# A change to a kernel

A Trainium2 kernel in raw Bass. Each change is traced through the code before it is run; then its result is given, and at the end why.

## The inputs

From the reference program:

~~~python
D_MODEL = 1024
BATCH = 1
SEQ = 512
DEPTH = 1
CHUNK = 64
MIX_WIDTH = D_MODEL
LRU_WIDTH = MIX_WIDTH // 2
ATT_WIDTH = MIX_WIDTH - LRU_WIDTH
LRU_BLOCKS = 8
LRU_BLOCK_W = LRU_WIDTH // LRU_BLOCKS
CONV_W = 4
LRU_C = 8.0
ATT_HEADS = 8
ATT_HEAD_DIM = ATT_WIDTH // ATT_HEADS
Q_BLOCK = 128
D_FF = -(-8 * D_MODEL // (3 * 256)) * 256
IN_COLS = 2 * LRU_WIDTH + 3 * ATT_WIDTH
EPS = 1e-6
GRID_W = 64
HEAD_DIM = 64
NA_HEADS = 8
NA_KH_MAX = 8
NA_KW = 16
NA_QBLK = 16
NA_BAND = 2 * NA_KW
NA_W = NA_HEADS * HEAD_DIM
GQA_HEADS = 8
GQA_KV_HEADS = 2
GQA_QBLK = 128
ROPE_THETA = 10000.0
GQA_Q_W = GQA_HEADS * HEAD_DIM
GQA_KV_W = GQA_KV_HEADS * HEAD_DIM
MEM_TOKENS = 256
MEM_HEADS = 4
MEM_HEAD_DIM = 128
MEM_W = MEM_HEADS * MEM_HEAD_DIM
N_BRANCH = 3
BRANCH_WIDTH = 512
GATE_W = N_BRANCH * D_MODEL
IN_W = 3 * NA_W + GQA_Q_W + 2 * GQA_KV_W + MEM_W + GATE_W
N_EXPERTS = 16
EC_CAPACITY_FACTOR = 2
D_FF_EXPERT = 1024
LN_EPS = 1e-5
RMS_EPS = 1e-6
NEG_INF = -1e30
def setup_inputs(seed=0):
    out = dict(first_inputs(seed))
    for name, value in second_inputs(seed + 1).items():
        if name != "x":
            out[name + "_2"] = value
    return out
def setup_inputs(seed=0):
    import zlib
    import numpy as np
    out = dict(_drawn_inputs(seed))
    spreads = {}
    factors = {'b_rg': 8.0,
     'b_ig': 8.0,
     'b_gate_2': 8.0,
     'na_rpb_2': 28.167,
     'gqa_q_gain_2': 8.0,
     'gqa_k_gain_2': 8.0,
     'ln2_b_2': 2.751}
    for name, (base, spread) in spreads.items():
        noise = np.random.default_rng([zlib.crc32(name.encode()), seed]).standard_normal(out[name].shape)
        drawn = base * np.exp(spread * noise) if base else spread * noise
        out[name] = __import__('jax').numpy.asarray(drawn.astype(out[name].dtype))
    for name, factor in factors.items():
        out[name] = (out[name] * factor).astype(out[name].dtype)
    return out
~~~

## The kernel

This version passes the check below. Parts that the changes do not touch are left out, as marked.

~~~python
from contextlib import ExitStack
import numpy as np
import concourse.bass as bass
from concourse import mybir
P = 128
S = 512
D = 1024
KT = D // P
TT = S // P
UC = 256
DFF = 2816
E = 16
CAP = 64
DFE = 1024
M = 256
QE = 4
RS = 13
# ... lines 18 to 21 left out
ALPHA = 2.0 ** 0.25
# ... lines 23 to 28 left out
AX = mybir.AxisListType.X
# ... lines 30 to 37 left out
    def __init__(self, kind, counts, after=None, kw=None, dst=None, src=None,
                 u=None, w=None, c0=0, K=KT, mode=None, evac=None, nt=S, row0=0, who=(), r0=0,
                 dh=None, dl=None, nf=0, T=TT, k0=0, cols=UC, scale=None, perm=False, f32=False, const=1.0, n0=0,
                 d=0, grow=None, rows=None,
                 att=None, h=0, half=0, n=0, hs=(), qt=(), nkt=(), a=None):
        self.kind, self.counts, self.after, self.kw, self.dst, self.src = kind, counts, after, kw, dst, src
        self.u, self.w, self.c0, self.K, self.mode, self.evac = u, w, c0, K, mode, evac
        self.nt, self.row0, self.who, self.r0 = nt, row0, who, r0
        self.dh, self.dl, self.nf, self.T, self.scale = dh, dl, nf, T, scale
        self.perm, self.f32, self.const, self.n0 = perm, f32, const, n0
        self.d, self.grow, self.rows = d, grow, rows
        self.k0, self.cols = k0, cols
# ... lines 50 to 53 left out
    at = {}
    for st in plan:
        st.at = dict(at)
# ... lines 57 to 60 left out
def build(nc, x, w_in, w_out, w_ffn_in, w_ffn_out, mem, w_in2, w_memkv, w_branch, w_out2, w_router,
# ... lines 62 to 64 left out
    def at(name, kb, shape, dt=F32):
        return nc.alloc_sbuf_tensor_at(name, shape, dt, offset=base + int(kb * 1024), align_bytes=32)
    def sem(name):
        return ctx.enter_context(nc.semaphore(name))
# ... lines 69 to 99 left out
    RAW = at("RAW", R0, [P, 2, KT * UC])
    RING = [at(f"RING{i}", kb, [P, 2048]) for i, kb in enumerate((*(R0 + 8 * i for i in range(8)), 181.5, 189.5, 197.5, 56, 16))]
    ONCE = {n: [at(f"ONCE{n}{h}", kb, [P, 1024]) for h, kb in enumerate(kbs)]
# ... lines 103 to 119 left out
    LNC = at("LNC", 180.9375, [P, 2, KT])
    GT = [at(f"GT{i}", kb, [P, 2, 2, S]) for i, kb in enumerate((72, 88, R0 + 40))]
    MG = at("MG", R0 + 48, [P, KT, S])
    X = at("X", 160.5, [P, TT, D])
# ... lines 124 to 127 left out
    ST = at("ST", 181, [P, 128])
# ... lines 129 to 138 left out
    SLOT = at("SLOT", 0.5625, [P, TT, E])
    CHO = at("CHO", 1, [P, 2, TT, E], F32R)
    CSUM = at("CSUM", 1.5, [P, 2, TT, E])
# ... lines 142 to 145 left out
    OHT = at("OHT", 4, [P, TT, QE * CAP], F32R)
    XS = [at(f"XS{i}", kb, [P, KT, QE, CAP]) for i, kb in enumerate((8, 48))]
    SS = at("SS", 24, [P, 2, S], F32R)
    HT = at("HT", 28, [P, 2, KT, P])
    SG = at("SG", 36, [P, DFE])
    YHM = at("YHM", 40, [P, D], F32R)
    YLM = at("YLM", 44, [P, D], F32R)
    Y7 = at("Y7", 48, [P, D])
    IOTA = at("IOTA", 205.5, [P, S])
    GCOL = at("GCOL", 180.8125, [P, E // 2])
    ICOL = at("ICOL", 180.875, [P, E // 2])
# ... lines 157 to 163 stand in the diff
    ROW7 = at("ROW7", 36, [P, D])
    AF = at("AF", 12, [32, 256])
    VAL = at("VAL", 14, [32, CAP])
    VSW = at("VSW", 14.25, [32, CAP])
    VMX = at("VMX", 14.5, [32, CAP])
    WR = at("WR", 34.25, [P, KT, 32])
    LGT = at("LGT", 15.5, [P, TT, E])
    X2H = at("X2H", 64, [P, TT, D], F32R)
    X2L = at("X2L", 80, [P, TT, D], F32R)
    ps = [ctx.enter_context(nc.psum_tensor(f"bank{i}", [P, 512], F32)) for i in range(8)]
    LIN, SB, TR, PV = ps[0:3], ps[3:5], ps[5:7], ps[7]
    TXB = [TR[0], TR[1], SB[0], SB[1]]
    ident = CST[:, C_ID:C_ID + P]
    ROWS = CST[0:16, C_LT:C_LT + 256]
    wr_rows = CST[:, C_NEG:C_NEG + KT * E].rearrange("p (k e) -> p k e", e=E)
    TX8 = [TR[0], TR[1], SB[0], SB[1], LIN[1], LIN[2], LIN[0], TR[0]]
# ... lines 180 to 182 left out
    raw_in = [sem(f"raw_in{i}") for i in range(2)]
    names = """w_hi w_lo res evA evD act_hi act_lo tx_ps tx_hi tx_lo ms sd rc nrm conv gmm sig ysm w0_hi w0_lo
               lexp lgl lt lm2 lsq lin lrec ysq yhi ylo grown qk mx e_ab p tr ptA ptD pv o rope rxn rope_p
               ms_hi ms_lo saved band0 band1 x2h x2l lgp lgs afp af top ixp rtok cols colg rcp pn ohi t1A t1D wrp xt_ps xtA xtD lgc lg2 sq ass rat lrs asq arc fms fsd fnr ftn""".split()
    names.extend(["rms_q", "rsd_q"])
    s = {n: sem(n) for n in names}
    x_in = [sem(f"x_in{t}") for t in range(TT)]
    consts_in, vec_in, mem_in, rows_in, b48_in, xre_in, out_in, bd_in, bd0, moe_in = (
        sem(n) for n in "consts_in vec_in mem_in rows_in b48_in xre_in out_in bd_in bd0 moe_in".split())
    xd = nc.dram_tensor("x_saved", (S, D), F32, kind="Internal").ap().rearrange("(t p) d -> p t d", p=P)
    win_rpb = nc.dram_tensor("win_rpb", (16, 120, 48), F32, kind="Internal").ap()
    win_in = sem("win_in")
    rows2_in = sem("rows2_in")
    wr_in = sem("wr_in")
    lnc_in = sem("lnc_in")
    gfin_in = sem("gfin_in")
    late_in = sem("late_in")
    def wait(e, name, values, less=0):
# ... lines 201 to 211 left out
    def unit(w, c0, K, mode, evac, dst=None, src="x", nt=S, row0=0, k0=0, split=0, **kw):
# ... lines 213 to 243 left out
    def in_parts(*args, parts, **kw):
        made = []
        def part(i):
# ... lines 247 to 254 left out
    def tx(src, dh, dl, nf, T, scale=None, perm=False, f32=False, const=1.0, **kw):
# ... lines 256 to 259 left out
    def rms(src, dst, d, grow=None, **kw):
# ... lines 261 to 309 left out
    rms(X, XN, D, ready=x_in)
    tx(XN, XH, XL, KT, TT, scale=V_GMIX, feeds="x", by_token=True)
# ... lines 312 to 351 left out
    def halves(part):
# ... lines 353 to 365 left out
    rms(X, XN, D, after=plan[-1])
    memv(0)()
    tx(XN, XH, XL, KT, TT, scale=V_GFFN, feeds="x")
# ... lines 369 to 439 left out
    tx(GQT, QG, None, 4, TT, f32=True, const=0.125, loose=True)
# ... lines 441 to 493 left out
    class Chain:
        def __init__(self, e, name):
            self.e, self.s, self.n = e, sem(name), 0
        def link(self, ins):
            ins.then_inc(self.s, 1)
            self.n += 1
            self.e.wait_ge(self.s, self.n)
# ... lines 501 to 506 left out
    def pieces(a, b):
        bank = TR[b][:, :].rearrange("p (k q) -> p k q", k=2)
# ... lines 509 to 545 left out
    def features(a):
# ... lines 547 to 553 left out
        if a.att == "gqa":
            q = slice(a.half * P, a.half * P + P)
            return PV[:, 0:P], hi[:, a.h, q], lo[:, a.h, q]
        hi, lo = (v[:, a.h, :].rearrange("p (r b c) -> p b c r", r=8, b=4)[:, a.half] for v in (hi, lo))
        return PV[:, 0:P].rearrange("p (c r) -> p c r", c=16), hi, lo
# ... lines 559 to 562 left out
    def rotate(engine, link, t, two, i, factors, op):
        xn = rope_views()[0]
        for n, col in enumerate(factors):
# ... lines 566 to 571 left out
        return engine.tensor_tensor(kk[:, :, i::2], two[:, 0, 8:10], two[:, 1, 8:10], op)
    QUADS = E // QE
    ring_in = [sem(f"ring_in{i}") for i in range(RS)]
    once_in = {n: sem(f"once_in{n}") for n in ONCE}
    used_half = sem("used_half")
    row1_ps, spread1, row_ps, spread, resid, whole = (sem(n) for n in "row1_ps spread1 row_ps spread resid whole".split())
# ... lines 578 to 585 stand in the diff
    order = [(kind, g, c) for kind, g in todo for c in range(16 if kind == "G" else 8)]
    chunks = len(order)
    done_at = {(kind, g): n + 1 for n, (kind, g, c) in enumerate(order)}
    ringed = [n for n in range(chunks) if n not in ONCE]
# ... lines 590 to 603 stand in the diff
            if kind == "G":
                return gu_v[:, 8 * (2 * g + c % 2) + c // 2, :]
            return dn_v[:, (2 * g + c % 2) * 4 + c // 2, :]
        def load(n):
            src, r = source(n), ring_place(n)
            if r is not None:
                sp.dma_start(RING[r % RS][:, :], src).then_inc(ring_in[r % RS], 16)
                return
            for h in range(2):
                if n == AFTER_LOGITS and h:
                    sp.wait_ge(s["lg2"], 1)
                sp.dma_start(ONCE[n][h][:, :], src[:, 1024 * h:1024 * h + 1024]).then_inc(once_in[n], 16)
        wait(sp, "pv", total)
        for r in (2, 3, 4, 8, 9, 10):
            load(ringed[r])
        wait(sp, "ms_hi", total)
        wait(sp, "ms_lo", total)
        for r in (5, 6, 7):
            load(ringed[r])
        wait(sp, "w_lo", total)
        for r in (0, 1):
            load(ringed[r])
        wait(sp, "res", total)
        for n in (*ringed[RS - 2:RS], 15, 34, 38, AFTER_LOGITS):
            load(n)
        sp.wait_ge(s["x2l"], TT)
        sp.wait_ge(s["xt_ps"], KT)
        for n in IN_X:
            load(n)
        def slot_free(n):
            sp.wait_ge(used, ringed[ring_place(n) - RS] + 1)
        for n in range(0, HALVED, 2):
            for h in range(2):
                sp.wait_ge(*((used, n + 2) if h else (used_half, n // 2 + 1)))
                for r in (RS + n, RS + n + 1):
                    src, c = source(ringed[r]), slice(1024 * h, 1024 * h + 1024)
                    sp.dma_start(RING[r % RS][:, c], src[:, c]).then_inc(ring_in[r % RS], 16)
# ... lines 641 to 654 stand in the diff
        sp.wait_ge(out_in, 16 * TT)
        sp.wait_ge(rows_out, 32)
    def experts_pool(pool, link):
        pool.wait_ge(gth, KT)
        pool.dma_start(ROWS[:, :], rows[1:5].rearrange("i (k c) -> (i k) c", c=256)).then_inc(rows2_in, 16)
        pool.wait_ge(gth, KT * QUADS)
        for t in range(TT):
            link(nc.gpsimd.tensor_tensor(RES[:, t, :], X2H[:, t, :].bitcast(F32), X2L[:, t, :].bitcast(F32),
# ... lines 663 to 669 left out
        for t in range(TT):
            pool.wait_ge(s["x2h"], TT + t + 1)
            nc.gpsimd.tensor_tensor(X2L[:, t, :], X[:, t, :], X2H[:, t, :].bitcast(F32),
                                    ALU.subtract).then_inc(s["x2l"], 1)
        pool.wait_ge(spread, 4)
        for t in range(TT):
            pool.wait_ge(s["ftn"], t + 1)
            nc.gpsimd.tensor_tensor(X[:, t, :], X[:, t, :], LN2R[:, 1, :], ALU.add).then_inc(s["fnr"], 1)
        pool.wait_ge(s["ftn"], TT + 1)
        nc.gpsimd.tensor_tensor(ROW6[:, :], ROW6[:, :], LN2R[:, 1, :], ALU.add).then_inc(s["fnr"], 1)
        def chosen_rows(row, j):
            pool.indirect_dma_start(out[0], bass.IndirectOffsetOnAxis(ap=IDX[:, j:j + 1], axis=0), row[:, :], None,
                                    bounds_check=S - 1, oob_is_err=False).then_inc(rows_out, 16)
        pool.wait_ge(dup, 1)
        pool.wait_ge(s["fnr"], TT + 1)
# ... lines 685 to 691 stand in the diff
        act.preload_act_table_set("exp_and_others")
        wait(act, "pv", total)
        act.dma_start(IOTA[:, :], consts[:, C_IOTA:C_IOTA + S]).then_inc(moe_in, 16)
        act.wait_ge(lnc_in, 32)
        for k in range(0, KT, 2):
            act.wait_ge(s["xt_ps"], k + 1)
            A(X2T[:, k, :], TX8[k][:, :], ACT.Identity, scale=LNC[:, 0, k:k + 1],
              bias=LNC[:, 1, k:k + 1]).then_inc(s["xtA"], 1)
        act.wait_ge(s["lgp"], 1)
        A(LGP[:, :], PV[:, :], ACT.Copy).then_inc(s["lgc"], 1)
        act.wait_ge(s["lgs"], 1)
        A(LGT[:, :, :], LGT[:, :, :], ACT.Exp).then_inc(s["afp"], 1)
        for t in range(EARLY, TT):
# ... lines 705 to 708 left out
            A(X2H[:, t, :], X[:, t, :], ACT.Copy).then_inc(s["x2h"], 1)
        act.wait_ge(s["af"], 1)
        A(RTOK[:, :, 1:1 + E], LGT[:, :, :], ACT.Copy).then_inc(s["rtok"], 1)
        for c in (0, 33):
            A(RTOK[:, :, c:c + 1], CST[:, C_TC:C_TC + TT].unsqueeze(2), ACT.Copy).then_inc(s["rtok"], 1)
        A(LTR[:, :], CST[:, C_LT:C_LT + P], ACT.Identity, scale=-1.0,
          bias=CST[:, C_ONE:C_ONE + 1]).then_inc(s["rtok"], 1)
        A(ONR[:, :], ones, ACT.Copy).then_inc(s["rtok"], 1)
        def outputs(g):
# ... lines 718 to 728 stand in the diff
              scale=ALPHA).then_inc(spread1, 1)
        def rows_spread(q):
            act.wait_ge(row_ps, q + 1)
            A(LN2R[:, q // 2, 512 * (q % 2):512 * (q % 2) + 512], TR[1][:, :], ACT.Copy).then_inc(spread, 1)
        def root(n):
            act.wait_ge(s["fms"], n + 1)
            A(ST[:, S_STD[n]:S_STD[n] + 1], ST[:, S_MEAN[n] + 1:S_MEAN[n] + 2], ACT.Sqrt,
              bias=CST[:, C_EPS5:C_EPS5 + 1]).then_inc(s["fsd"], 1)
        def scaled(n):
            act.wait_ge(fct, n + 1)
            rows = X[:, n, :] if n < TT else ROW6[:, :]
            A(rows, rows, ACT.Copy, scale=ST[:, S_REC[n]:S_REC[n] + 1]).then_inc(s["ftn"], 1)
        def tokens(p, batches):
            for d in (2 * j + i for j in batches for i in range(2)):
                act.wait_ge(gth, KT * p + d + 1)
                bank = SB[d % 2][:, 0:QE * CAP]
                A(XS[p % 2][:, d, :, :], bank.rearrange("p (e c) -> p e c", e=QE), ACT.Identity,
                  scale=LNC[:, 0, d:d + 1], bias=LNC[:, 1, d:d + 1]).then_inc(xsc, 1)
# ... lines 747 to 752 left out
        def hidden(g):
            for i in range(2):
                act.wait_ge(tp, 2 * g + i + 1)
                bank = (LIN if g == LAST else TR)[i]
                A(HT[:, g % 2, 4 * i:4 * i + 4, :], bank[:, :].rearrange("p (f s) -> p f s", s=P),
                  ACT.Copy).then_inc(hc, 1)
        tokens(0, range(4))
        for kind, g in todo:
            if kind == "D":
# ... lines 762 to 766 left out
                if g < LAST:
                    act.wait_ge(used, done_at["D", g])
# ... lines 769 to 777 left out
            if g == LAST - 1:
                for t in range(TT):
                    act.wait_ge(whole, t + 1)
                    A(X2H[:, t, :], X[:, t, :], ACT.Copy).then_inc(s["x2h"], 1)
# ... lines 782 to 798 left out
    def experts_dve(dve, chain):
        V, link = nc.vector, chain.link
# ... lines 801 to 824 left out
        V.tensor_reduce(THR[:, :], VMX[:, :], AX, ALU.min).then_inc(s["top"], 1)
# ... lines 826 to 843 left out
        def slot_columns(p):
            dve.wait_ge(s["cols"], p + 1)
# ... lines 846 to 857 left out
        def outputs(g):
            for h in range(2):
                dve.wait_ge(yh, 2 * g + h + 1)
                c = slice(512 * h, 512 * h + 512)
                V.scalar_tensor_tensor(YLM[:, c], YB[g][h][:, :], GCOL[:, g:g + 1],
                                       YHM[:, c].bitcast(F32), ALU.mult, ALU.subtract).then_inc(yl, 1)
        def accumulate(g, k):
            dve.wait_ge(sct, 8 * g + k + 1)
            xs = X[:, k // 2, 512 * (k % 2):512 * (k % 2) + 512]
            if g == 0:
                V.tensor_copy(xs, TR[k % 2][:, :]).then_inc(acc, 1)
            else:
                V.tensor_tensor(xs, TR[k % 2][:, :], xs, ALU.add).then_inc(acc, 1)
# ... lines 871 to 875 left out
        def slots_of(g):
            V.tensor_scalar(SS[:, g % 2, :], IOTA[:, :], ICOL[:, g:g + 1], None, ALU.is_equal).then_inc(ssr, 1)
        def same_tokens():
            dve.wait_ge(ids, 1)
            V.memset(TWICE[:, :], 0.0)
            for j in range(2):
# ... lines 882 to 899 stand in the diff
        def deviation(n):
            dve.wait_ge(s["fsd"], n + 1)
            return V.reciprocal(ST[:, S_REC[n]:S_REC[n] + 1], ST[:, S_STD[n]:S_STD[n] + 1])
        def token_moments(t):
            moments(t, [X[:, t, 512 * h:512 * h + 512] for h in range(2)])
        def token_centred(t):
            link(centred(t, X[:, t, :], X[:, t, :], LN2R[:, 0, :]))
            deviation(t).then_inc(fct, 1)
        for idx, (kind, x) in enumerate(todo):
            if kind == "G":
# ... lines 910 to 919 left out
                if x == LAST:
                    dve.wait_ge(spread, 4)
                    dve.wait_ge(s["x2h"], 2 * TT)
                    dve.wait_ge(s["x2l"], 2 * TT)
# ... lines 924 to 931 left out
            elif x < LAST:
# ... lines 933 to 941 left out
                if x == LAST - 1:
                    dve.wait_ge(fsc, 1)
                    moments(TT, [SB[h][:, :] for h in range(2)])
                    for h in range(2):
                        c = slice(512 * h, 512 * h + 512)
                        ins = centred(TT, ROW6[:, c], SB[h][:, :], LN2R[:, 0, c])
                    link(ins)
# ... lines 949 to 958 stand in the diff
            c = slice(512 * h, 512 * h + 512)
            V.scalar_tensor_tensor(ROW7[:, c], ROW7[:, c], ST[:, S_REC[TT + 1]:S_REC[TT + 1] + 1], LN2R[:, 1, c],
                                   ALU.mult, ALU.add).then_inc(row7, 1)
    def experts_pe(pe):
        T = nc.tensor
        for name in ("o", "p", "ptA", "ptD", "tx_hi", "tx_lo"):
# ... lines 965 to 1000 left out
        pe.wait_ge(s["x2h"], 1)
# ... lines 1002 to 1004 left out
        T.transpose(LIN[1][:, 0:E], THR[0:E, :].to_broadcast([E, P]), ident[0:E, 0:E]).then_inc(s["ixp"], 1)
# ... lines 1006 to 1019 left out
        pe.wait_ge(s["x2l"], TT)
        def gather(p, d):
            if d == 0:
                pe.wait_ge(oht, 2 * p + 1)
                if p:
                    pe.wait_ge(yl, max(2, 2 * (2 * p - 2)))
# ... lines 1026 to 1034 left out
        def columns(p, scattered):
            if scattered:
                pe.wait_ge(acc, scattered)
            for j in range(2):
                for t in range(TT):
                    ins = T.matmul(TR[1][:, 34 * j:34 * j + 34], OHT[:, t, P * j:P * j + P], RTOK[:, t, :],
                                   start=t == 0, stop=t == TT - 1)
            ins.then_inc(s["cols"], 1)
        def scatter(g, k):
            t, c = slice(k // 2 * P, k // 2 * P + P), slice(512 * (k % 2), 512 * (k % 2) + 512)
            if k == 0:
                pe.wait_ge(yh, 2 * g + 2)
                pe.wait_ge(yl, 2 * g + 2)
# ... lines 1048 to 1051 left out
                pe.wait_ge(acc, 8 * g + k - 1)
            T.matmul(TR[k % 2][:, :], SS[:, g % 2, t], YHM[:, c], start=True, stop=False)
            T.matmul(TR[k % 2][:, :], SS[:, g % 2, t], YLM[:, c], start=False, stop=True).then_inc(sct, 1)
        def slot_ids():
            pe.wait_ge(s["colg"], QUADS)
            pe.wait_ge(xsc, KT * QUADS)
            pe.wait_ge(yl, 2 * (LAST - 2))
# ... lines 1059 to 1082 stand in the diff
                pe.wait_ge(acc, scattered)
            banks = LIN if g == LAST else TR
            for f in range(KT):
                c = slice(f // 2 * 2 * P + f % 2, f // 2 * 2 * P + 2 * P, 2)
                ins = T.transpose(banks[f // 4][:, f % 4 * P:f % 4 * P + P], SG[:, c], ident)
                if f % 4 == 3:
                    ins.then_inc(tp, 1)
        def spread_row(bank, first, landed):
            for h in range(2):
                r = first + h
                ins = T.matmul(bank[:, 256 * h:256 * h + 256], ident[0:16, r:r + 1].to_broadcast([16, P]), ROWS[:, :],
                               start=True, stop=True)
            ins.then_inc(landed, 1)
        def landed(n):
            r = ring_place(n)
            if r is None:
                pe.wait_ge(once_in[n], 32)
            elif n < chunks - 2:
                pe.wait_ge(ring_in[r % RS], 16 * (r // RS + 1 + (r >= RS and r % RS < HALVED)))
        def gate_up(g, c, n):
# ... lines 1103 to 1105 left out
            for b in range(4):
                if c == 1 and g:
# ... lines 1108 to 1111 left out
                    else:
                        pe.wait_ge(hm, 2 * g + b - 3)
                        if g % 2 == 0:
                            pe.wait_ge(yl, 2 * g + b - 3)
                T.matmul(GU[b][0:CAP, :], XS[p % 2][:, k, e, :], weight(n - 1, 512 * b), start=k == 0, stop=k == KT - 1)
                ins = T.matmul(GU[b][CAP:P, :], XS[p % 2][:, k, e + 1, :], weight(n, 512 * b),
# ... lines 1118 to 1121 left out
        def down(g, c, n):
            r = c // 2
            if r == 0:
                pe.wait_ge(hc, 2 * g + 2)
                if g == LAST - 1:
                    pe.wait_ge(hm, 2 * LAST + 2)
                elif g % 2:
                    pe.wait_ge(hm, 2 * g + 2)
                elif g:
# ... lines 1131 to 1143 stand in the diff
            if n < chunks - 1:
                ins.then_inc(used, 2)
        for d in range(2):
            gather(0, d)
        scattered = 0
        for n, (kind, x, c) in enumerate(order):
            if c == 0:
# ... lines 1151 to 1154 left out
            if (kind, x) == ("D", 1) and c == 6:
# ... lines 1156 to 1163 left out
            if c % 2:
# ... lines 1165 to 1170 left out
                if kind == "D" and x % 2 == 0 and 0 < x < LAST - 1 and c == 7:
                    pe.wait_ge(hc, 2 * x + 4)
                    columns(x // 2 + 1, 8 * scattered)
                if (kind, x) == ("D", LAST - 3) and c in (1, 5):
                    for h in range(2):
                        if c == 1:
                            pe.wait_ge(rows2_in, 16)
                            pe.wait_ge(su, 2 * LAST - 2)
                        else:
                            pe.wait_ge(spread1, h + 1)
                        spread_row(LIN[h], 4 * (c // 4) + 2 * h, row1_ps)
# ... lines 1182 to 1192 stand in the diff
                        pe.wait_ge(spread, q)
                    else:
                        pe.wait_ge(acc, 8 * scattered)
                        pe.wait_ge(hc, 2 * LAST)
                    spread_row(TR[1], 8 + 2 * q, row_ps)
                if prev and prev[0] == "D" and prev[1] < LAST - 1 and c < 7:
                    if c == 1:
                        pe.wait_ge(hc, 4 * (prev[1] // 2 + 1))
                    for k in ((0, 1, 2), (3, 4, 5), (6, 7))[c // 2]:
                        scatter(prev[1], k)
                    scattered = prev[1] + 1
# ... lines 1204 to 1214 stand in the diff
    def _(sp):
        for t in range(TT):
            sp.dma_start(X[:, t, :], xv[t]).then_inc(x_in[t], 16)
        for st in plan:
            if st.kind == "unit":
                u, K = st.u, st.K
                if u >= 2:
                    sp.wait_ge(s["w_lo"], u - 1)
                if u == 1:
                    sp.wait_ge(raw_in[0], 32)
                dst = RAW[:, u % 2, :K * st.cols].rearrange("p (k c) -> p k c", c=st.cols)
                if st.evac == "ffn":
                    for g in range(2):
                        src = st.w[:, g * DFF + st.c0:g * DFF + st.c0 + P].rearrange("(k p) c -> p k c", p=P)
                        sp.dma_start(dst[:, :, g * P:g * P + P], src).then_inc(raw_in[u % 2], 16)
                else:
                    src = st.w[st.row0:st.row0 + K * P, st.c0:st.c0 + st.cols].rearrange("(k p) c -> p k c", p=P)
                    for h in range(2):
                        kk = slice(h * K // 2, (h + 1) * K // 2)
                        sp.dma_start(dst[:, kk, :], src[:, kk, :]).then_inc(raw_in[u % 2], 16)
                if u == 1:
                    sp.dma_start(MEMT[:, :, :], mem[0].rearrange("(t p) d -> p t d", p=P)).then_inc(mem_in, 16)
                    for a, b in ((C_LT, C_ONE), (C_COS, C_N1)):
                        sp.dma_start(CST[:, a:b], consts[:, a:b]).then_inc(late_in, 16)
# ... lines 1239 to 1241 left out
    def _(pool):
# ... lines 1243 to 1261 left out
        for st in plan:
# ... lines 1263 to 1271 left out
            elif st.kind == "band":
                wait(pool, "evA", st.at)
                wait(pool, "evD", st.at)
                cols = slice(256 * st.half, 256 * st.half + 256)
                bs = (0, 8, 24, 32)[st.h]
                for b in range(2):
                    for a in range(2):
                        pool.dma_start(VB[(2 * b + a) * 32:(2 * b + a) * 32 + 32, st.h, :, cols],
                                       VN[a * 64 + bs:a * 64 + bs + 32, b::2, cols]).then_inc(s[f"band{st.half}"], 16)
# ... lines 1281 to 1287 left out
            elif st is router:
                pool.wait_ge(s["wrp"], 1)
                for t in range(TT):
                    if t == EARLY:
                        pool.wait_ge(s["af"], 1)
                    pool.wait_ge(s["x2h"], t + 1)
                    nc.gpsimd.tensor_tensor(X2L[:, t, :], X[:, t, :], X2H[:, t, :].bitcast(F32),
                                            ALU.subtract).then_inc(s["x2l"], 1)
# ... lines 1296 to 1310 left out
    def _(act):
        chain = Chain(act, "act_chain")
        link = chain.link
        A = nc.scalar.activation
# ... lines 1315 to 1320 left out
        def split_hi(u):
# ... lines 1322 to 1328 left out
            if u == 0:
                A(WH[:, 0, :n // 2], RAW[:, 0, :n // 2], ACT.Copy).then_inc(s["w0_hi"], 1)
                return
            A(WH[:, u % 2, :n], RAW[:, u % 2, :n], ACT.Copy).then_inc(s["w_hi"], 1)
        def evacuate(st, now):
# ... lines 1334 to 1339 left out
            for r in now.now:
                n, who = st.r0 + r, st.who[r]
                bank = LIN[lin_of[n]]
                if st.evac == "ffn" and r == 1:
                    act.wait_ge(s["evD"], res_shares[n][1])
                    f = st.kw["f"]
                    A(AH[:, f, :], FP[:, f % 2, :], ACT.Copy).then_inc(s["act_hi"], 1)
# ... lines 1347 to 1386 left out
        for st in plan:
# ... lines 1388 to 1393 left out
            elif k == "tx":
                for f in range(st.nf):
                    act.wait_ge(s["tx_ps"], st.n0 + f + 1)
                    src, dst = TXB[(st.n0 + f) % 4][:, :st.T * P], st.dh[:, f, :]
                    if "by_token" in st.kw:
                        src = ps[f][:, :]
                    scale = st.const if st.scale is None else vec(st.scale + f)
                    A(dst, src, ACT.Copy, scale=scale).then_inc(s["tx_hi"], 1)
                    if "by_token" in st.kw and f == KT // 2 - 1:
                        half = slice(KT // 2 * UC, KT * UC)
                        A(WH[:, 0, half], RAW[:, 0, half], ACT.Copy).then_inc(s["w_hi"], 1)
            elif k == "rms" and "ready" in st.kw:
                for t in range(TT):
# ... lines 1407 to 1410 left out
                    A(ST[:, 4 + t:5 + t], ST[:, t:t + 1], ACT.Sqrt, scale=1.0 / st.d, bias=eps6).then_inc(s["sd"], 1)
                split_hi(0)
                act.wait_ge(vec_in, 16)
            elif k == "rms":
# ... lines 1415 to 1417 left out
                for t in range(TT):
# ... lines 1419 to 1422 left out
                    A(ST[:, 4 + t:5 + t], ST[:, t:t + 1], ACT.Sqrt, scale=1.0 / st.d, bias=eps6).then_inc(s["sd"], 1)
            elif k == "ln":
                for t in range(TT):
# ... lines 1426 to 1432 left out
                    if t < EARLY:
                        act.wait_ge(s["t1A"], t + 1)
                        A(X2H[:, t, :], X[:, t, :], ACT.Copy).then_inc(s["x2h"], 1)
# ... lines 1436 to 1467 left out
            elif k == "lnorm":
                act.wait_ge(s["res"], st.r0 + 1)
                A(ST[:, 32:36], LIN[lin_of[st.r0]][:, 0:TT], ACT.Sqrt, scale=1.0 / 512, bias=eps6).then_inc(s["evA"], 1)
                act.preload_act_table_set("sigmoid_and_others")
            elif k == "lsplit":
                wait(act, "res", st.after.end)
                for c in range(4):
                    A(XH[:, c, :], YL_[:, c, :], ACT.Copy, scale=vec(V_GLRU + c)).then_inc(s["yhi"], 1)
# ... lines 1476 to 1491 left out
            elif k == "asum":
                act.wait_ge(s["asq"], 1)
                A(ST[:, 36:40], ST[:, 124:128], ACT.Sqrt, scale=1.0 / 512, bias=eps6).then_inc(s["arc"], 1)
            elif k == "O" and st.a.att == "stick":
# ... lines 1496 to 1498 left out
                A(hi, src, ACT.Copy, scale=vec(V_GATT + st.a.h)).then_inc(s["ohi"], 1)
            elif k == "O":
# ... lines 1501 to 1504 left out
                A(hi, src, ACT.Copy).then_inc(s["ohi"], 1)
            elif k == "msplit":
                wait(act, "evD", st.at)
                wait(act, "res", st.at)
                for f in range(st.n0, st.n0 + st.n):
                    A(XH[:, f, :], MG[:, f, :], ACT.Copy, scale=0.5).then_inc(s["ms_hi"], 1)
        experts_act(act, chain)
    @block.vector
    def _(dve):
        chain = Chain(dve, "dve_chain")
        link = chain.link
        V = nc.vector
# ... lines 1517 to 1530 left out
        def evacuate(st, now):
            for r in now.now:
# ... lines 1533 to 1535 left out
                bank = LIN[lin_of[n]]
# ... lines 1537 to 1539 left out
                if st.evac == "ffn":
                    f = st.kw["f"]
                    dve.wait_ge(s["evA"], res_shares[n][0])
                    V.tensor_tensor(FP[:, f % 2, :], bank[:, :], FG[:, f % 2, :], ALU.mult).then_inc(s["evD"], 1)
# ... lines 1544 to 1547 left out
                elif st.evac == "accX":
                    dve.wait_ge(s["evD"], st.at["evD"])
                    if "part" in st.kw:
                        dve.wait_ge(s["rat" if st.kw["part"] else "lrs"], 1)
# ... lines 1552 to 1555 left out
                    V.tensor_tensor(xs, shaped(st, bank), xs, ALU.add).then_inc(s["evD"], 1)
# ... lines 1557 to 1565 left out
                elif st.evac == "mixX":
                    dve.wait_ge(xre_in, 16)
                    V.scalar_tensor_tensor(xs, xs, ALPHA, shaped(st, bank), ALU.mult, ALU.add).then_inc(s["evD"], 1)
                elif st.evac == "branch":
                    dve.wait_ge(s["evA"], now.at["evA"])
                    m, g = MG[:, 2 * st.kw["j"] + r, :], gate_home(st.kw["g"], st.kw["j"])[:, r, :]
                    if st.kw["g"] == 0:
                        V.scalar_tensor_tensor(m, g, 1.0, bank[:, :], ALU.add, ALU.mult).then_inc(s["evD"], 1)
# ... lines 1574 to 1576 left out
                else:
                    V.tensor_copy(st.dst(r), shaped(st, bank)).then_inc(s["evD"], 1)
# ... lines 1579 to 1605 left out
        def maxima(a):
            n, v = a.n, [0, 0]
            for i in range(0 if a.att == "na" else 2, 3):
                for j in range(2):
# ... lines 1610 to 1626 left out
                    else:
                        V.tensor_reduce(ST[:, 16 + c:17 + c], src, AX, ALU.max, negate=True).then_inc(s["mx"], 1)
# ... lines 1629 to 1671 left out
        for st in plan:
# ... lines 1673 to 1706 left out
            elif k == "rms":
                if st is fin:
                    dve.wait_ge(gfin_in, 16)
                for t in range(TT):
# ... lines 1711 to 1714 left out
                    V.tensor_scalar(st.dst[:, t, :], st.src[:, t, :], r, None, ALU.mult).then_inc(s["nrm"], 1)
# ... lines 1716 to 1719 left out
            elif k == "ln":
# ... lines 1721 to 1728 left out
                V.tensor_copy(WR[:, :, 0:E], wr_rows).then_inc(s["wrp"], 1)
# ... lines 1730 to 1809 left out
    def _(pe):
        T = nc.tensor
        pe.wait_ge(consts_in, 32)
        def product(st, now):
# ... lines 1814 to 1846 left out
            for r in now.now:
                n = st.r0 + r
                bank = LIN[lin_of[n]]
# ... lines 1850 to 2028 left out
    for at, f in ((C_COS, np.cos), (C_SIN, np.sin)):
# ... lines 2030 to 2032 left out
def kernel(**inputs):
# ... lines 2034 to 2036 left out
    def cols(v):
# ... lines 2038 to 2056 left out
~~~

## The check

Each version is built for the chip and then run in the instruction-level simulator with its race detector on. The run must end, and the outputs must be finite and agree with the reference within bounds. A version can fail by a data race, a semaphore race, a deadlock, NaN or inf, wrong values, a read of memory that it has not written, or a refusal by the build. The simulator fills memory that was never written with NaN and refuses most reads of bytes that still belong to an earlier tile.

## Change 1, to the kernel above

~~~diff
--- before.py
+++ after.py
@@ -157,7 +157,7 @@
     LN2R = at("LN2R", 8, [P, 2, D])
     DUP = at("DUP", 24, [P, 2, P], F32R)
     DUP7 = at("DUP7", 25, [P, P])
-    TWICE = at("TWICE", 25.5, [P, 2])
+    TWICE = at("TWICE", 25.5, [P, 3])
     IDF = at("IDF", 25.53125, [P, 2])
     IDX = at("IDX", 25.5625, [P, 2], U32)
     ROW6 = at("ROW6", 0, [P, D])
@@ -578,8 +578,7 @@
     (used, oht, ssr, gth, xsc, su, hm, tp, hc, yh, yl, sct, acc) = (
         sem(n) for n in "used oht ssr gth xsc su hm tp hc yh yl sct acc".split())
     GU = [LIN[0], LIN[1], LIN[2], PV]
-    YB = [[LIN[2], PV] if g % 2 else SB for g in range(E // 2 - 2)] + [[LIN[2], PV], LIN[0:2]]
-    ZB = [SB, TR]
+    YB = [[LIN[2], PV] if g % 2 else SB for g in range(E // 2 - 2)] + [[LIN[2], PV]]
     gu_v = w_gu[0].rearrange("e (k p) f -> p (e k) f", p=P)
     dn_v = w_down[0].rearrange("e (i p k) d -> p (e i) (k d)", k=2, p=P)
     todo = [(kind, 2 * q + i) for q in range(QUADS) for kind in "GD" for i in range(2)]
@@ -590,14 +589,17 @@
     place_of = {n: r for r, n in enumerate(ringed)}
     def ring_place(n):
         return place_of.get(n)
-    def weight(n, f):
+    def weight(n, f, wide=512):
         r = ring_place(n)
-        return ONCE[n][f // 1024][:, f % 1024:f % 1024 + 512] if r is None else RING[r % RS][:, f:f + 512]
+        return ONCE[n][f // 1024][:, f % 1024:f % 1024 + wide] if r is None else RING[r % RS][:, f:f + wide]
     LAST = E // 2 - 1
-    last_in = [sem(f"last_in{h}") for h in range(2)]
+    LAST_COLS = (slice(0, 512), slice(512, 768), slice(768, D))
+    LAST_Y = [LIN[i][:, 0:c.stop - c.start] for i, c in enumerate(LAST_COLS)]
+    LAST_Z = [b[:, 0:c.stop - c.start] for b, c in zip((*TR, PV), LAST_COLS)]
+    last_in = [sem(f"last_in{i}") for i in range(len(LAST_COLS))]
     row_half, fsc, fct = sem("row_half"), sem("fsc"), sem("fct")
     ids, dup, rows_out, row7 = (sem(n) for n in "ids dup rows_out row7".split())
-    S_STD, S_REC, S_MEAN, S_PART = (4, 5, 6, 7, 118, 30), (8, 9, 10, 11, 119, 31), (96, 98, 100, 102, 116, 28), (48, 60, 72, 84, 104, 16)
+    S_STD, S_REC, S_MEAN, S_PART = (4, 5, 6, 7, 118, 42), (8, 9, 10, 11, 119, 43), (96, 98, 100, 102, 116, 40), (48, 60, 72, 84, 104, 16)
     def experts_sp(sp):
         def source(n):
             kind, g, c = order[n]
@@ -641,14 +643,13 @@
         for n in ringed[RS + HALVED:-2]:
             slot_free(n)
             load(n)
-        for h in range(2):
+        for i, c in enumerate(LAST_COLS):
             for n in (chunks - 2, chunks - 1):
-                if h == 0:
+                if i == 0:
                     slot_free(n)
                 src = dn_v[:, (2 * LAST + n % 2) * 4 + 3, :].rearrange("p (k d) -> p k d", k=2)
                 slot = RING[ring_place(n) % RS][:, :].rearrange("p (k d) -> p k d", k=2)
-                c = slice(512 * h, 512 * h + 512)
-                sp.dma_start(slot[:, :, c], src[:, :, c]).then_inc(last_in[h], 16)
+                sp.dma_start(slot[:, :, c], src[:, :, c]).then_inc(last_in[i], 16)
         for t in range(TT):
             sp.wait_ge(s["fnr"], t + 1)
             sp.dma_start(out[0].rearrange("(t p) d -> t p d", p=P)[t], X[:, t, :]).then_inc(out_in, 16)
@@ -685,7 +686,6 @@
         pool.wait_ge(out_in, 16 * TT)
         chosen_rows(ROW6, 0)
         pool.wait_ge(row7, 2)
-        pool.wait_ge(rows_out, 16)
         chosen_rows(ROW7, 1)
     def experts_act(act, chain):
         A = nc.scalar.activation
@@ -718,11 +718,13 @@
             act.wait_ge(s["colg"], g // 2 + 1)
             if g and g < LAST:
                 act.wait_ge(sct, 8 * g)
-            dst = Y7 if g == LAST else YHM
+            if g == LAST:
+                for i, c in enumerate(LAST_COLS):
+                    act.wait_ge(row_half, i + 1)
+                    A(Y7[:, c], LAST_Y[i], ACT.Copy, scale=GCOL[:, g:g + 1]).then_inc(yh, 1)
+                return
             for h in range(2):
-                if g == LAST:
-                    act.wait_ge(row_half, h + 1)
-                A(dst[:, 512 * h:512 * h + 512], YB[g][h][:, :], ACT.Copy, scale=GCOL[:, g:g + 1]).then_inc(yh, 1)
+                A(YHM[:, 512 * h:512 * h + 512], YB[g][h][:, :], ACT.Copy, scale=GCOL[:, g:g + 1]).then_inc(yh, 1)
         def residual_rows(q):
             act.wait_ge(row1_ps, q + 1)
             A(LN1R[:, q // 2, 512 * (q % 2):512 * (q % 2) + 512], LIN[q % 2][:, :], ACT.Copy,
@@ -882,18 +884,20 @@
                 V.tensor_scalar(DUP[:, j, :], SB[0][:, P * j:P * j + P], ICOL[:, LAST - 1:LAST], None, ALU.is_equal)
             link(V.tensor_scalar(DUP7[:, :], SB[0][:, P:2 * P], ICOL[:, LAST:LAST + 1], None, ALU.is_equal))
             V.tensor_reduce(TWICE[CAP:P, 0:1], DUP[CAP:P, 0, 0:CAP].bitcast(F32), AX, ALU.add)
-            link(V.tensor_reduce(TWICE[CAP:P, 1:2], DUP7[CAP:P, 0:CAP], AX, ALU.add))
-            link(V.scalar_tensor_tensor(IDF[:, :], TWICE[:, :], float(2 * S), ICOL[:, LAST - 1:LAST + 1],
+            V.tensor_reduce(TWICE[CAP:P, 1:2], DUP7[CAP:P, 0:CAP], AX, ALU.add)
+            link(V.tensor_reduce(TWICE[:, 2:3], DUP[:, 1, :].bitcast(F32), AX, ALU.add))
+            link(V.scalar_tensor_tensor(IDF[:, :], TWICE[:, 0:2], float(2 * S), ICOL[:, LAST - 1:LAST + 1],
                                         ALU.mult, ALU.add))
+            link(V.scalar_tensor_tensor(IDF[:, 0:1], TWICE[:, 2:3], float(2 * S), IDF[:, 0:1], ALU.mult, ALU.add))
             V.tensor_copy(IDX[:, :], IDF[:, :]).then_inc(dup, 1)
-        def moments(n, halves):
-            for h in range(2):
+        def moments(n, parts):
+            for i, part in enumerate(parts):
                 if n > TT:
-                    dve.wait_ge(fsc, h + 2)
-                ins = V.bn_stats(ST[:, S_PART[n] + 6 * h:S_PART[n] + 6 * h + 6], halves[h])
+                    dve.wait_ge(fsc, max(i, 1) + 1)
+                ins = V.bn_stats(ST[:, S_PART[n] + 6 * i:S_PART[n] + 6 * i + 6], part)
             link(ins)
-            V.bn_aggr(ST[:, S_MEAN[n]:S_MEAN[n] + 2],
-                      ST[:, S_PART[n]:S_PART[n] + 12].rearrange("p (i c) -> p i c", i=2)).then_inc(s["fms"], 1)
+            V.bn_aggr(ST[:, S_MEAN[n]:S_MEAN[n] + 2], ST[:, S_PART[n]:S_PART[n] + 6 * len(parts)].rearrange(
+                "p (i c) -> p i c", c=6)).then_inc(s["fms"], 1)
             dve.wait_ge(s["fms"], n + 1)
         def centred(n, dst, src, gain):
             return V.scalar_tensor_tensor(dst, src, ST[:, S_MEAN[n]:S_MEAN[n] + 1], gain, ALU.subtract, ALU.mult)
@@ -949,10 +953,9 @@
                     deviation(TT).then_inc(fct, 1)
             if idx + 1 < len(todo) and todo[idx + 1][0] == "D" and todo[idx + 1][1] < LAST - 1:
                 slots_of(todo[idx + 1][1])
-        moments(TT + 1, [TR[h][:, :] for h in range(2)])
-        for h in range(2):
-            c = slice(512 * h, 512 * h + 512)
-            ins = centred(TT + 1, ROW7[:, c], TR[h][:, :], LN2R[:, 0, c])
+        moments(TT + 1, [LAST_Z[0][:, 0:256], LAST_Z[0][:, 256:512], *LAST_Z[1:]])
+        for z, c in zip(LAST_Z, LAST_COLS):
+            ins = centred(TT + 1, ROW7[:, c], z, LN2R[:, 0, c])
         link(ins)
         link(deviation(TT + 1))
         for h in range(2):
@@ -1059,24 +1062,13 @@
             for j in range(2):
                 ins = T.transpose(SB[0][:, P * j:P * j + P], ICOL[:, LAST - 1 + j:LAST + j].to_broadcast([P, P]), ident)
             ins.then_inc(ids, 1)
-        def own_rows(j, h):
-            if j == 0 and h == 0:
-                pe.wait_ge(dup, 1)
-                pe.wait_ge(s["x2h"], 2 * TT)
-                pe.wait_ge(s["x2l"], 2 * TT)
-            if j and h:
-                pe.wait_ge(spread, 4)
-            c = slice(512 * h, 512 * h + 512)
+        def own_rows(j, bank, c):
             for t in range(TT):
-                T.matmul(ZB[j][h][:, :], OHT[:, t, P * j:P * j + P], X2H[:, t, c], start=t == 0, stop=False)
-                T.matmul(ZB[j][h][:, :], OHT[:, t, P * j:P * j + P], X2L[:, t, c], start=False, stop=False)
-        def same_rows(j):
-            for h in range(2):
-                c = slice(512 * h, 512 * h + 512)
-                T.matmul(ZB[j][h][:, :], DUP[:, j, :], YHM[:, c], start=False, stop=False)
-                ins = T.matmul(ZB[j][h][:, :], DUP[:, j, :], YLM[:, c], start=False, stop=j == 0)
-            if j == 0:
-                ins.then_inc(fsc, 1)
+                T.matmul(bank, OHT[:, t, P * j:P * j + P], X2H[:, t, c], start=t == 0, stop=False)
+                T.matmul(bank, OHT[:, t, P * j:P * j + P], X2L[:, t, c], start=False, stop=False)
+        def same_rows(j, bank, c):
+            T.matmul(bank, DUP[:, j, :], YHM[:, c], start=False, stop=False)
+            return T.matmul(bank, DUP[:, j, :], YLM[:, c], start=False, stop=j == 0)
         def hidden(g, scattered):
             pe.wait_ge(hm, 2 * g + 2)
             if scattered:
@@ -1131,13 +1123,17 @@
                     pe.wait_ge(yl, 2 * g)
                 if g % 2 == 0 and 0 < g < LAST - 1:
                     pe.wait_ge(xsc, 4 * g + 16)
-            for h in range(2):
+            places = list(zip(LAST_Y, LAST_COLS)) if g == LAST else [
+                (YB[g][h][:, :], slice(512 * h, 512 * h + 512)) for h in range(2)]
+            for i, (bank, c) in enumerate(places):
                 if n == chunks - 1:
-                    pe.wait_ge(last_in[h], 32)
+                    pe.wait_ge(last_in[i], 32)
+                if g == LAST and r == 0 and i == 2:
+                    pe.wait_ge(yl, 2 * LAST - 1)
                 for k in range(2):
                     for e in range(2):
-                        ins = T.matmul(YB[g][h][e * CAP:e * CAP + CAP, :], HT[:, g % 2, 2 * r + k, CAP * e:CAP * e + CAP],
-                                       weight(n - 1 + e, D * k + 512 * h),
+                        ins = T.matmul(bank[e * CAP:e * CAP + CAP, :], HT[:, g % 2, 2 * r + k, CAP * e:CAP * e + CAP],
+                                       weight(n - 1 + e, D * k + c.start, c.stop - c.start),
                                        start=r == 0 and k == 0, stop=r == 3 and k == 1)
                 if n == chunks - 1:
                     ins.then_inc(row_half, 1)
@@ -1182,11 +1178,16 @@
                 if (kind, x) == ("G", LAST - 1) and c == 9:
                     slot_ids()
                 if (kind, x) == ("G", LAST - 1) and c == 15:
-                    own_rows(0, 0)
+                    pe.wait_ge(dup, 1)
+                    pe.wait_ge(s["x2h"], 2 * TT)
+                    pe.wait_ge(s["x2l"], 2 * TT)
+                    own_rows(0, SB[0][:, :], slice(0, 512))
                 if (kind, x) == ("G", LAST) and c == 1:
-                    own_rows(0, 1)
+                    own_rows(0, SB[1][:, :], slice(512, D))
                 if (kind, x) == ("G", LAST) and c in (13, 15):
-                    own_rows(1, c // 2 - 6)
+                    if c == 15:
+                        pe.wait_ge(spread, 4)
+                    own_rows(1, LAST_Z[c // 2 - 6], LAST_COLS[c // 2 - 6])
                 if (kind, x) == ("G", LAST) and 4 < c < 12:
                     q = c // 2 - 2
                     if q:
@@ -1204,11 +1205,15 @@
                 if (kind, x) == ("D", LAST) and c == 1:
                     pe.wait_ge(yh, 2 * LAST)
                     pe.wait_ge(yl, 2 * LAST)
-                    same_rows(0)
-                    same_rows(1)
-        for h in range(2):
-            pe.wait_ge(yh, E - 1 + h)
-            T.matmul(TR[h][:, :], DUP7[:, :], Y7[:, 512 * h:512 * h + 512], start=False, stop=True).then_inc(fsc, 1)
+                    for h in range(2):
+                        ins = same_rows(0, SB[h][:, :], slice(512 * h, 512 * h + 512))
+                    ins.then_inc(fsc, 1)
+                    own_rows(1, LAST_Z[2], LAST_COLS[2])
+                    for z, cols in zip(LAST_Z, LAST_COLS):
+                        same_rows(1, z, cols)
+        for i, c in enumerate(LAST_COLS):
+            pe.wait_ge(yh, E - 1 + i)
+            T.matmul(LAST_Z[i], DUP7[:, :], Y7[:, c], start=False, stop=True).then_inc(fsc, 1)
     block = ctx.enter_context(nc.Block())
     xv = x[0].rearrange("(t p) d -> t p d", p=P)
     @block.sync
~~~

### Trace

1. Hunks in order.
- `TWICE` grows to [P,3].
- `YB` loses its entry for g=7; `ZB` goes.
- `weight` gains `wide`. `LAST_COLS` = 0:512, 512:768, 768:1024. `LAST_Y` = LIN[0], LIN[1][:, :256], LIN[2][:, :256]. `LAST_Z` = TR[0], TR[1][:, :256], PV[:, :256]. `last_in` has three semaphores. The ST columns of n=5 move: STD 42, REC 43, MEAN 40.
- SP: the last two chunks load in three column pieces.
- Pool: `pool.wait_ge(rows_out, 16)` between the two `chosen_rows` is removed.
- ACT `outputs(LAST)`: three copies into `Y7`; `yh` rises to 17.
- DVE `same_tokens`: a third reduce and a second `IDF` update. `moments` takes any number of parts.
- DVE tail: four parts, three `centred`.
- PE: `own_rows` and `same_rows` take a bank, with their waits moved to the callers; `down` uses three places; the final loop has three trips.

2. Space and indices. `TWICE` starts at 25.5 KiB = 26112 and takes 12 bytes; `IDF` starts at 25.53125 KiB = 26144, so nothing overlaps. `V.memset(TWICE[:, :], 0.0)` covers all three columns. `S_PART[5]` = 16 with four parts of 6 spans 16:40. MEAN is 40:42, STD 42, REC 43, and the next part range starts at 48. The four parts are each 256 columns wide. One new semaphore is added; the total cannot be formed from the printed lines.

3. Weight loads. chunks = 8·16 + 8·8 = 192, LAST = 7. For n = 190, 191 each piece i gives two DMAs, so `last_in[i]` ends at 32, and PE waits `last_in[i] >= 32`, the full count. Piece 1 reads `weight(n-1+e, 1024k+512, 256)`, ring columns 512:768 and 1536:1792, which equals `slot[:, :, 512:768]`. For a ONCE chunk, `f % 1024 + wide` is at most 768+256 = 1024. These reads are covered.

4. Counts. `row_half` is raised three times and ACT waits for 1, 2, 3. `yh` is 14 after g=6, then 15, 16, 17; PE waits `E - 1 + i` = 15, 16, 17. `fsc` is 1 after `same_rows(0)`, then 2, 3, 4. DVE waits `max(i, 1) + 1` = 2, 2, 3, 4 for TR[0] low, TR[0] high, TR[1] and PV. Every wait has its increment, so no hang arises here.

5. Does LIN[2] get overwritten while still read? `YB[6]` = [LIN[2], PV]. In `down(7)` with r=0, i=2, the first matmul into LIN[2] follows `pe.wait_ge(yl, 13)`. Values 13 and 14 of `yl` are g=6 with h=0 and h=1, so 13 marks the end of the DVE read of LIN[2]. That DVE op first waited `yh >= 13`, the ACT read of the same bank. LIN[0] and LIN[1] stay behind `pe.wait_ge(hc, 16)`. The wait on `yl` 13 closes it.

6. Does PV conflict? `own_rows(1, LAST_Z[2], ...)` follows `yh >= 14` and `yl >= 14`, the last readers of PV as `YB[6][1]`. Its earlier role as `GU[3]` ended before `down(6)` wrote it, behind `hm >= 16`. It opens with `start=t == 0`, and later writes into PV use `start=False`, with no other group started in that bank. TR[1] is now written 256 wide after `spread >= 4`; the `start` clears the bank's bits, and only columns 0:256 accumulate. ACT reads LIN[i] while PE writes LIN[i+1], and DVE reads TR[0] while PE writes TR[1]: different banks each time. `OHT`, `X2H` and `X2L` are read later than before. `LN2R` starts at 8 KiB, exactly where `OHT` (4 KiB + 4 KiB) ends. Pool adds to `X` and ACT scales `X`, not the X2 copies. No printed line rewrites them in that window.

7. The moved waits. `dup`, `x2h`, `x2l` still precede the first `own_rows`, and `spread >= 4` still precedes TR[1]. None is lost.

8. DVE neighbours. The unlinked reduce into `TWICE[CAP:P, 1:2]` is followed by a linked reduce on the same in-order queue, and `IDF` is computed after that link. The new reduce reads `DUP[:, 1, :]`, written two ops earlier, before the link on `DUP7`. Both `IDF` updates are linked before the copy to `IDX`. These reads are ordered.

9. Values of the new index. `SB[0][:, P*j + col]` holds the token id of slot col of group 6+j, so `DUP[p, 1, col]` = (id7[col] == id6[p]). Its row sum is nonzero when the token of group-6 slot p is also chosen in group 7. That index gets at least 1024 added, passes `bounds_check=S - 1`, and is skipped with `oob_is_err=False`. The row for such a token is written from `ROW7`, which already includes the group-6 term through `DUP[:, 1, :]`. At run time the two scatters name disjoint rows, and the intended values agree.

10. The removed wait. Both calls issue `pool.indirect_dma_start(out[0], ... ap=IDX[:, j:j + 1] ...)` with `.then_inc(rows_out, 16)`. Is the second ordered after the first? The second now waits only on `row7 >= 2`, which comes from DVE and has no dependence on `rows_out`. The Trainium skill, "DMA: Bandwidth & Descriptors", states that one queue does not order two DMAs and that only the completion semaphore does. So both writes can be in flight together. On the chip they touch different rows, by step 9. The destination operand of each, however, is the whole of `out[0]`. Whether the race detector judges an indirect write by the declared operand or by the rows actually written, the Trainium skill does not say.

11. The semaphore side. The only wait left on `rows_out` is `sp.wait_ge(rows_out, 32)`, the full sum of both increments, which no partial mix can meet. Removing the wait for 16 adds no semaphore race. Both scatters still follow `out_in >= 64`, so the plain stores of `X` are ordered before them.

12. Weighing. Steps 2 to 9 and 11 close on printed lines. The one open place is the pair of unordered scatters into `out[0]`. The simulator executes the instruction with real indices, so it has the written rows available, and step 9 shows them disjoint for any data: group-6 duplicates and group-7 overlaps are pushed out of bounds. No byte is written twice without order. The riskiest new access is `chosen_rows(ROW7, 1)`, closed by the second `IDF` update using `TWICE[:, 2:3]`. If the detector counts the full operand, the failure would be a data race on `out[0]`; otherwise the version is forecast to pass.

Verdict before the run: it passes the check (chance of passing: 62 in 100).

### Result

The version passed the check. It also gave the right result on a Trainium2 chip.

## Why change 1 passed

A near version failed with a data race:

~~~text
PsumBankConflict: PSUM bank conflict (core 0): Activation READ(bank1) and the earlier PE WRITE(bank1) both use PSUM bank 1, partitions 0-31, and nothing orders them: the earlier instruction is PE instruction #6608 and engine Activation is only synchronized with PE instructions through #6607.
Prior Instruction I-14366 :  PE Matmult wait:S[last_in2]>=32 out=[dt.float32@bank1_set+256:[[512, 64], [1, 256]]] in=[dt.float32@RING2_82_set+768:[[2048, 128], [1, 256]], dt.float32@HT_147_set+1792:[[2048, 128], [1, 64]]] start_tensor_calc=False stop_tensor_calc=False tile_size=(128, 64) tile_position=(0, 0) 
[cut]
~~~

From that version to this one (the hunks that bear on the fault; 4 others are left out):

~~~diff
--- before.py
+++ after.py
@@ -579,6 +579,5 @@
         sem(n) for n in "used oht ssr gth xsc su hm tp hc yh yl sct acc".split())
     GU = [LIN[0], LIN[1], LIN[2], PV]
-    YB = [[LIN[2], PV] if g % 2 else SB for g in range(E // 2 - 2)] + [[LIN[2], PV], LIN[0:2]]
-    ZB = [SB, TR]
+    YB = [[LIN[2], PV] if g % 2 else SB for g in range(E // 2 - 2)] + [[LIN[2], PV]]
     gu_v = w_gu[0].rearrange("e (k p) f -> p (e k) f", p=P)
     dn_v = w_down[0].rearrange("e (i p k) d -> p (e i) (k d)", k=2, p=P)
@@ -596,10 +595,10 @@
     LAST = E // 2 - 1
     LAST_COLS = (slice(0, 512), slice(512, 768), slice(768, D))
+    LAST_Y = [LIN[i][:, 0:c.stop - c.start] for i, c in enumerate(LAST_COLS)]
+    LAST_Z = [b[:, 0:c.stop - c.start] for b, c in zip((*TR, PV), LAST_COLS)]
     last_in = [sem(f"last_in{i}") for i in range(len(LAST_COLS))]
     row_half, fsc, fct = sem("row_half"), sem("fsc"), sem("fct")
     ids, dup, rows_out, row7 = (sem(n) for n in "ids dup rows_out row7".split())
     S_STD, S_REC, S_MEAN, S_PART = (4, 5, 6, 7, 118, 42), (8, 9, 10, 11, 119, 43), (96, 98, 100, 102, 116, 40), (48, 60, 72, 84, 104, 16)
-    def in_bank(banks, c):
-        return banks[c.start // 512][:, c.start % 512:c.start % 512 + c.stop - c.start]
     def experts_sp(sp):
         def source(n):
@@ -723,5 +722,5 @@
                 for i, c in enumerate(LAST_COLS):
                     act.wait_ge(row_half, i + 1)
-                    A(Y7[:, c], in_bank(YB[g], c), ACT.Copy, scale=GCOL[:, g:g + 1]).then_inc(yh, 1)
+                    A(Y7[:, c], LAST_Y[i], ACT.Copy, scale=GCOL[:, g:g + 1]).then_inc(yh, 1)
                 return
             for h in range(2):
@@ -1137,13 +1124,16 @@
                 if g % 2 == 0 and 0 < g < LAST - 1:
                     pe.wait_ge(xsc, 4 * g + 16)
-            for i, c in enumerate(LAST_COLS if n == chunks - 1 else (slice(0, 512), slice(512, D))):
+            places = list(zip(LAST_Y, LAST_COLS)) if g == LAST else [
+                (YB[g][h][:, :], slice(512 * h, 512 * h + 512)) for h in range(2)]
+            for i, (bank, c) in enumerate(places):
                 if n == chunks - 1:
                     pe.wait_ge(last_in[i], 32)
+                if g == LAST and r == 0 and i == 2:
+                    pe.wait_ge(yl, 2 * LAST - 1)
                 for k in range(2):
                     for e in range(2):
-                        ins = T.matmul(in_bank(YB[g], c)[e * CAP:e * CAP + CAP, :],
-                                       HT[:, g % 2, 2 * r + k, CAP * e:CAP * e + CAP],
+                        ins = T.matmul(bank[e * CAP:e * CAP + CAP, :], HT[:, g % 2, 2 * r + k, CAP * e:CAP * e + CAP],
                                        weight(n - 1 + e, D * k + c.start, c.stop - c.start),
-                                       start=r == 0 and k == 0, stop=r == 3 and k == 1 and c.stop % 512 == 0)
+                                       start=r == 0 and k == 0, stop=r == 3 and k == 1)
                 if n == chunks - 1:
                     ins.then_inc(row_half, 1)
~~~

The easiest place to break is the three-piece split of the last down projection, where ScalarE copies piece i after `act.wait_ge(row_half, i + 1)` while TensorE already writes piece i+1.

The near version placed the pieces with `in_bank(YB[g], c)` over `LIN[0:2]`. Columns 512:768 went to columns 0:256 of `LIN[1]` (bank1), and columns 768:1024 to columns 256:512 of the same bank. The message names the first matmul of the third piece: it waits on `last_in2`, writes `bank1_set+256`, and reads weights at +768 and `HT` at +1792 = 1024 + 6·128 (r=3, k=0, e=0). The ScalarE read of bank1 is the copy of the second piece: the matmul just before #6608 is the one that raises `row_half` to 2, so `row_half >= 2` orders the copy only up to #6607, one instruction short of #6608.

The deciding rule is in the Trainium skill, "PSUM — Partial Sum Buffer", and the message agrees: two engines in one bank and quadrant at once collide even on disjoint columns.

`LAST_Y = [LIN[i][:, 0:c.stop - c.start] ...]` gives each piece its own bank, so each copy waits for the last write to the bank it reads. The extra bank `LIN[2]` still holds the result of group 6, and `pe.wait_ge(yl, 2 * LAST - 1)` (13) holds its first write until VectorE, and before it ScalarE, has read it. The kernel before the change was safe because each of its two halves filled a whole bank.

The trace in hindsight. The forecast was right. Step 6 decided it ("different banks each time"), with step 5 closing the reuse of `LIN[2]`. Step 8 is false in "written two ops earlier": `DUP[:, 1, :]` is written four VectorE instructions before the new reduce (`DUP7` and two reduces lie between); the link still orders it. Step 12 ranked the unordered scatters as the main risk and guessed that the detector uses the written rows. The pass settles that the pair is not flagged; on the chip the disjoint indices of step 9 carry it, and that run was right. Step 6 rested on left-out lines for the writers of `OHT`, and step 2 for other users of `ST` columns 16:44.

To carry over. When a matmul output is split into finer column pieces so that evacuation starts earlier, map each piece to its PSUM bank and check that no piece is read while TensorE still writes another piece of that bank and quadrant. For each bank newly taken, find the wait on its previous reader.
